# A change to a kernel

A Trainium2 kernel in raw Bass. Each change is traced through the code before it is run; then its result is given, and at the end why.

## The inputs

From the reference program:

~~~python
D_MODEL = 1024
BATCH = 1
SEQ = 256
DEPTH = 1
RMS_EPS = 1e-6
N_MIX_GROUPS = 4
GROUP_W = D_MODEL // N_MIX_GROUPS
D_MIX = N_MIX_GROUPS * GROUP_W
HGRN_HEADS = 4
HGRN_DK = GROUP_W // HGRN_HEADS
HGRN_DV = GROUP_W // HGRN_HEADS
HGRN_CHUNK = 64
S5_CH = 16
S5_GROUPS = GROUP_W // S5_CH
S5_STATE = 64
S5_DT_MIN = 1e-3
S5_DT_MAX = 1e-1
RWKV_HS = 64
RWKV_HEADS = GROUP_W // RWKV_HS
RWKV_W_LORA = 64
RWKV_A_LORA = 64
RWKV_V_LORA = 32
RWKV_G_LORA = 128
RWKV_GN_EPS = 64e-5
RWKV_SIZES = (GROUP_W, GROUP_W, GROUP_W, RWKV_W_LORA, RWKV_A_LORA, RWKV_G_LORA)
RWKV_COLS = 3 * GROUP_W + RWKV_W_LORA + RWKV_A_LORA + RWKV_G_LORA
LRU_HEADS = 4
LRU_HD = GROUP_W // LRU_HEADS
LRU_CONV = 4
LRU_C = 8.0
MOE_GROUPS = 4
MOE_PER_GROUP = 8
N_EXPERTS = MOE_GROUPS * MOE_PER_GROUP
MOE_TOPK = 2
D_EXPERT = 512
COL_SIZES = (GROUP_W, GROUP_W, GROUP_W, GROUP_W, GROUP_W, RWKV_COLS, GROUP_W, GROUP_W)
D_IN = 7 * GROUP_W + RWKV_COLS
~~~

The reference program's inputs, by name, type and shape:

~~~text
x: float32 [1, 256, 1024]
norm1_w: float32 [1, 1024]
w_in: float32 [1, 1024, 2816]
hgrn_lb_logits: float32 [1, 256]
hgrn_norm_w: float32 [1, 256]
s5_lambda_re: float32 [1, 16, 64]
s5_lambda_im: float32 [1, 16, 64]
s5_log_dt: float32 [1, 16]
s5_b_re: float32 [1, 16, 64, 16]
s5_b_im: float32 [1, 16, 64, 16]
s5_c_re: float32 [1, 16, 16, 64]
s5_c_im: float32 [1, 16, 16, 64]
s5_d: float32 [1, 256]
s5_w_glu: float32 [1, 256, 512]
rwkv_mu: float32 [1, 1024]
rwkv_w0: float32 [1, 256]
rwkv_w2: float32 [1, 64, 256]
rwkv_a0: float32 [1, 256]
rwkv_a2: float32 [1, 64, 256]
rwkv_g2: float32 [1, 128, 256]
rwkv_k_k: float32 [1, 256]
rwkv_k_a: float32 [1, 256]
rwkv_r_k: float32 [1, 256]
rwkv_v0: float32 [0, 256]
rwkv_v1: float32 [0, 256, 32]
rwkv_v2: float32 [0, 32, 256]
rwkv_ln_w: float32 [1, 256]
rwkv_ln_b: float32 [1, 256]
lru_conv_w: float32 [1, 4, 256]
lru_conv_b: float32 [1, 256]
lru_wa: float32 [1, 4, 64, 64]
lru_ba: float32 [1, 256]
lru_wx: float32 [1, 4, 64, 64]
lru_bx: float32 [1, 256]
lru_lambda: float32 [1, 256]
merge_gain: float32 [1, 1024]
w_out: float32 [1, 1024, 1024]
norm2_w: float32 [1, 1024]
moe_coarse_w: float32 [1, 1024, 4]
moe_coarse_b: float32 [1, 4]
moe_fine_w: float32 [1, 4, 1024, 8]
moe_fine_b: float32 [1, 4, 8]
moe_w_gate: float32 [1, 32, 1024, 512]
moe_w_up: float32 [1, 32, 1024, 512]
moe_w_down: float32 [1, 32, 512, 1024]
final_norm_w: float32 [1024]
~~~

## The kernel

This version passes the check below. Parts that the changes do not touch are left out, as marked.

~~~python
import math
from contextlib import ExitStack
import concourse.bass as bass
from concourse import mybir
F32 = mybir.dt.float32
I32 = mybir.dt.int32
U32 = mybir.dt.uint32
ALU = mybir.AluOpType
ACT = mybir.ActivationFunctionType
AX = mybir.AxisListType
P = 128
SEQ = 256
D_MODEL = 1024
DC = D_MODEL // P
GROUP_W = 256
NB = GROUP_W // P
TB = SEQ // P
# ... lines 18 to 24 stand in the diff
NCH = SEQ // CH
NM = NB * NCH
RW_C = math.exp(-0.5)
LEVELS = int(math.log2(CH))
HG_LEVELS = (128, 64, 32, 16, 8, 4, 2, 1)
S5_T = 8
# ... lines 31 to 40 left out
TWO_PI = 2 * math.pi
TP1 = 6.28125
TP2 = 0.0019350051879882812
TP3 = TWO_PI - TP1 - TP2
MAGIC = 12582912.0
# ... lines 46 to 60 left out
def build_layer(nc, x, xT, params, small, glu, router, w_in, w_out, norm2_w, final_w, w_gate, w_up, w_down, out, dbg=None):
    with ExitStack() as ctx:
        def sb(name, shape, dt=F32):
            return ctx.enter_context(nc.sbuf_tensor(name, shape, dt))
        def sem(name):
            return ctx.enter_context(nc.semaphore(name))
        ring = sb("ring", [P, UNITS * UNIT])
        spread = sb("spread", [P, 8192])
# ... lines 69 to 73 left out
        lxp = sb("lxp", [P, NB, SEQ + 3])
        kept = {n: sb("kept_" + n, [P, NB, SEQ]) for n in ("hf", "hq", "hi", "su", "lg", "hg")}
        kept["lx"] = lxp
        kept.update(pads)
        ident = sb("ident", [P, P])
        ones = sb("ones", [P, P])
        headsum = sb("headsum", [P, P])
        ident64 = sb("ident64", [P, CH])
        lev = sb("lev", [P, LEVELS, CH])
        m_strict = sb("m_strict", [P, CH])
        m_incl = sb("m_incl", [P, CH])
        xor_i = kept["hg"][:, 0, 0:2 * CH].rearrange("p (a b) -> p a b", a=2).bitcast(I32)
        xor_f = kept["hg"][:, 1, 0:CH]
        cst = sb("cst", [P, 8])
        state = sb("state", [P, 2, NB, CH])
        state_g = sb("state_g", [P, NB, CH])
        rhs_t = sb("rhs_t", [P, NB, CH])
# ... lines 91 to 97 stand in the diff
        iota = kept["hq"][:, 1, 0:SLOTS]
        iota32 = kept["hq"][:, 1, SLOTS:SLOTS + N_EXPERTS]
        rout = kept["hi"][:, :, :].rearrange("p a b -> p (a b)")[:, 0:DC * 36 + 36]
        banks8 = ctx.enter_context(nc.psum_tensor("banks8", [P, 8, 512], F32))
        ps = [banks8[:, i, :] for i in range(8)]
        def w(i, n=1):
            return work[:, i:i + n, :].rearrange("p a b -> p (a b)")
        def w3(i):
            return work[:, i, :].rearrange("p (a b) -> p a b", a=NB)
        def pc(name, j=0):
            a, _ = PCOL[name]
            return par[:, a + j:a + j + 1]
        def pcs(name):
            a, n = PCOL[name]
            return par[:, a:a + n]
        def sc(name):
            a, n = SCOL[name]
            return sml[:, a:a + n]
        def flat(t):
            return t[:, :, :].rearrange("p a b -> p (a b)")
# ... lines 118 to 122 left out
        s_wout = sem("s_wout")
        s_xnat = sem("s_xnat")
# ... lines 125 to 128 left out
        v_own = sem("v_own")
        a_own = sem("a_own")
        g_own = sem("g_own")
        consts = sem("consts")
# ... lines 133 to 139 left out
        proj_kept = sem("proj_kept")
# ... lines 141 to 143 left out
        lora_act = sem("lora_act")
# ... lines 145 to 147 left out
        head_mm = sem("head_mm")
        kk_max = sem("kk_max")
# ... lines 150 to 152 left out
        score_mm = sem("score_mm")
        score_kept = sem("score_kept")
        nat_mm = sem("nat_mm")
        nat_kept = sem("nat_kept")
        lev_m = sem("lev_m")
        lev_p = sem("lev_p")
        lev_pk = sem("lev_pk")
        lev_x = sem("lev_x")
        lev_xk = sem("lev_xk")
        ch_rhs = sem("ch_rhs")
        ch_rhsk = sem("ch_rhsk")
        ch_u = sem("ch_u")
        ch_uk = sem("ch_uk")
        ch_s = sem("ch_s")
        ch_sk = sem("ch_sk")
        ch_y = sem("ch_y")
        y_kept = sem("y_kept")
# ... lines 170 to 175 stand in the diff
        hg_diff = sem("hg_diff")
        hg_e = sem("hg_e")
        hg_scaled = sem("hg_scaled")
# ... lines 179 to 189 left out
        s5_dt = sem("s5_dt")
        s5_th = sem("s5_th")
        s5_trig = sem("s5_trig")
        s5_b = sem("s5_b")
        s5_bt = sem("s5_bt")
        s5_bu = sem("s5_bu")
        s5_rot = sem("s5_rot")
        s5_x = sem("s5_x")
        s5_y = sem("s5_y")
        s5_pre = sem("s5_pre")
        s5_gelu = sem("s5_gelu")
        s5_glu = sem("s5_glu")
        s5_sig = sem("s5_sig")
        lr_sp = sem("lr_sp")
        lr_xc = sem("lr_xc")
        lr_coef = sem("lr_coef")
        lr_mm = sem("lr_mm")
        lr_gates = sem("lr_gates")
        lr_ln = sem("lr_ln")
        lr_sq = sem("lr_sq")
        lr_gelu = sem("lr_gelu")
        mg_sq = sem("mg_sq")
        mg_mm = sem("mg_mm")
        mg_rstd = sem("mg_rstd")
        mixed = sem("mixed")
# ... lines 215 to 254 left out
        cosT = spread[:, 0:2048].rearrange("p (j t) -> p j t", j=S5_T)
        sinT = spread[:, 2048:4096].rearrange("p (j t) -> p j t", j=S5_T)
        s5w = [spread[:, 4096 + 1024 * i:4096 + 1024 * (i + 1)].rearrange("p (j t) -> p j t", j=4) for i in range(4)]
# ... lines 258 to 263 stand in the diff
        def mix_ap(n, b):
            t = mixT[n]
            return t[:, b, 1:SEQ + 1] if n == 2 else t[:, b, :]
        def mix3(n):
            t = mixT[n]
            return t[:, :, 1:SEQ + 1] if n == 2 else t[:, :, :]
# ... lines 270 to 273 left out
        lg = work[:, 12, 0:72].rearrange("p (b n) -> p b n", b=TB)
# ... lines 275 to 299 left out
        def _(sp):
            sp.dma_start(xs[:, :], xT).then_inc(s_x, 16)
            sp.dma_start(par[:, :], params).then_inc(s_x, 16)
            sp.dma_start(win(0), w_in[0]).then_inc(s_win[0], 16)
            sp.dma_start(sml[:, :], small).then_inc(s_small, 16)
            for n in range(1, 11):
                sp.dma_start(win(n), w_in[n]).then_inc(s_win[n], 16)
            def load_unit(u, e, first=False):
                for ab in range(2):
                    src = (wg_d, wg_d, wu_d, wu_d, wd_d, wd_d)[u]
                    sp.dma_start(unit_w(u, ab), src[e + ab, :, (u % 2) * 2048:(u % 2 + 1) * 2048]).then_inc(unit_full[u], 16)
            for u in range(UNITS):
                sp.wait_ge(proj_mm, min(2 * u + 2, 11))
                load_unit(u, 0)
            sp.dma_start(xs[:, 0:1024], glu).then_inc(s_xnat, 16)
            sp.wait_ge(s5_glu, 1)
            sp.dma_start(hN, x.rearrange("(b p) d -> p b d", p=P)).then_inc(s_xnat, 16)
            sp.dma_start(wo, w_out.rearrange("(c p) n -> p c n", p=P)).then_inc(s_wout, 16)
            sp.wait_ge(mixed, 4)
            sp.dma_start(rout, router).then_inc(s_rows, 16)
            sp.dma_start(n2w, norm2_w.partition_broadcast(P)).then_inc(s_rows, 16)
            sp.dma_start(fw, final_w.partition_broadcast(P)).then_inc(s_rows, 16)
            if dbg is not None:
                for n in range(4):
                    sp.dma_start(dbg[n], mix3(n)).then_inc(s_out, 16)
                sp.wait_ge(s_out, 64)
            with sp.Fori(1, PAIRS) as i:
                for u in range(UNITS):
                    sp.wait_ge(unit_free[u], i)
                    load_unit(u, 2 * i)
            sp.wait_ge(routed, 2)
# ... lines 331 to 343 left out
        def _(pool):
            G = nc.gpsimd
            n = [0]
            def link(ins, s=None):
                n[0] += 1
                ins.then_inc(g_own, 1)
                pool.wait_ge(g_own, n[0])
# ... lines 351 to 387 left out
        def _(pe):
# ... lines 389 to 394 left out
            for g in range(11):
# ... lines 396 to 405 left out
                if g == 2:
# ... lines 407 to 413 left out
                    for b in range(NB):
                        i = mm(ps[4][:, b * SEQ:(b + 1) * SEQ], g2[:, b * P:(b + 1) * P], pads["wag"][:, 1, 1:SEQ + 1], start=True, stop=True)
                    i.then_inc(lora_mm, 1)
                    pe.wait_ge(kk_sq, 1)
                    mm(ps[5], headsum[:, :], w(8), start=True, stop=True).then_inc(head_mm, 1)
# ... lines 419 to 426 stand in the diff
                        r = slice(64 * h, 64 * h + 64)
# ... lines 428 to 435 stand in the diff
                if k == 2:
                    pe.wait_ge(score_kept, 1)
                for m in range(NM):
                    for h in range(2):
                        r = slice(64 * h, 64 * h + 64)
                        b, c = m // NCH, m % NCH
                        src = pads["v"][r, b, 1 + c * CH:1 + (c + 1) * CH] if k == 0 else w(1 + k)[r, m * CH:(m + 1) * CH]
                        i = mm(ps[banks[k]][r, m * CH:(m + 1) * CH], src, ident64[r, :], start=True, stop=True)
                i.then_inc(nat_mm, 1)
            for l in range(LEVELS):
                pe.wait_ge(lev_m, l + 1)
                if l >= 1:
                    pe.wait_ge(lev_xk, 2 * l)
                if l == 0:
                    pe.wait_ge(score_kept, 4)
                for m in range(NM):
                    for h in range(2):
# ... lines 453 to 458 stand in the diff
                        for h in range(2):
                            r = slice(64 * h, 64 * h + 64)
                            i = mm(ps[4][r, m * CH:(m + 1) * CH], w(12)[r, m * CH:(m + 1) * CH], w(13)[r, m * CH:(m + 1) * CH], start=True, stop=True)
                    i.then_inc(lev_x, 1)
                for m in range(NM):
                    for h in range(2):
# ... lines 465 to 471 stand in the diff
                    pe.wait_ge(ch_sk, 2 * c)
                for b in range(NB):
                    m = b * NCH + c
# ... lines 475 to 480 left out
                i.then_inc(ch_rhs, 1)
                pe.wait_ge(ch_rhsk, c + 1)
# ... lines 483 to 487 left out
                i.then_inc(ch_u, 1)
                pe.wait_ge(ch_uk, c + 1)
                if c < NCH - 1:
                    for b in range(NB):
                        m = b * NCH + c
                        for h in range(2):
                            r = slice(64 * h, 64 * h + 64)
                            o = ps[5][r, b * CH:(b + 1) * CH]
# ... lines 496 to 565 stand in the diff
                for tb in range(TB):
                    i = pe.transpose(ps[5][:, tb * 256 + b * P:tb * 256 + (b + 1) * P], kept["hi"][:, b, tb * P:(tb + 1) * P], ident[:, :])
            i.then_inc(hg_vt, 1)
            pe.wait_ge(hg_vn, 1)
            for li, L in enumerate(HG_LEVELS):
                pe.wait_ge(hg_scaled, li + 1)
                if li >= 4:
                    pe.wait_ge(hg_sck, li - 3)
# ... lines 574 to 729 left out
        def _(act):
            A = nc.scalar
            n_own = [0]
            def link(ins):
                n_own[0] += 1
                ins.then_inc(a_own, 1)
                act.wait_ge(a_own, n_own[0])
            act.wait_ge(consts, 1)
            act.wait_ge(s_x, 32)
            A.activation(w(0, 2), xs[:, 0:1024], ACT.Square).then_inc(sq_act, 1)
            def inv_sqrt(src, dst, eps_col, scale, ready):
                link(A.activation(dst, src, ACT.Ln, bias=cst[:, eps_col:eps_col + 1], scale=scale))
                A.activation(dst, dst, ACT.Exp, scale=-0.5).then_inc(ready, 1)
            act.wait_ge(ms_mm, 1)
            inv_sqrt(ps[2][:, 0:SEQ], rstd[:, :], 0, 1.0 / D_MODEL, rstd1)
            def keep(g):
                name = GROUPS[g]
                act.wait_ge(proj_mm, g + 1)
                src = ps[g % 2].rearrange("p (b t) -> p b t", b=NB)
# ... lines 749 to 755 stand in the diff
            A.activation(pads["wag"][:, 1, 1:SEQ + 1], pads["wag"][:, 1, 1:SEQ + 1], ACT.Sigmoid).then_inc(wag_act, 1)
            keep(2)
            act.wait_ge(lora_mm, 1)
            for b in range(NB):
                A.activation(w3(9)[:, b, :], ps[2][:, b * SEQ:(b + 1) * SEQ], ACT.Sigmoid, bias=pc("w0", b)).then_inc(lora_act, 1)
            for b in range(NB):
                A.activation(w3(10)[:, b, :], ps[3][:, b * SEQ:(b + 1) * SEQ], ACT.Sigmoid, bias=pc("a0", b)).then_inc(lora_act, 1)
            A.copy(w(15), ps[4]).then_inc(lora_act, 1)
# ... lines 764 to 766 left out
            A.activation(w(12), w(11), ACT.Exp, scale=-RW_C).then_inc(rw_exp, 1)
            A.activation(w(13), w(11), ACT.Exp, scale=RW_C).then_inc(rw_exp, 1)
            act.wait_ge(rw_cum, 2)
            A.activation(w(14), w(9), ACT.Exp, scale=-RW_C).then_inc(rw_exp, 1)
            act.wait_ge(kk_max, 1)
            link(A.activation(w(8), w(8), ACT.Ln, scale=2.0 ** 20))
            A.activation(w(8), w(8), ACT.Exp, scale=-0.5, bias=cst[:, 1:2]).then_inc(kk_inv, 1)
# ... lines 774 to 834 stand in the diff
            A.copy(w(14), ps[5]).then_inc(hg_vn, 1)
            for k, L in enumerate(HG_LEVELS):
                act.wait_ge(hg_diff, k + 1)
                d = w(13).rearrange("p (n two l) -> p n two l", two=2, l=L)
                A.activation(d[:, :, 0, :], d[:, :, 0, :], ACT.Exp, scale=-1.0).then_inc(hg_e, 1)
                A.activation(d[:, :, 1, :], d[:, :, 1, :], ACT.Exp).then_inc(hg_e, 1)
            act.wait_ge(hg_omm, 1)
            link(A.activation(w(0), ps[2], ACT.Ln, bias=cst[:, 0:1], scale=1.0 / HEAD))
            A.activation(w(0), w(0), ACT.Exp, scale=-0.5).then_inc(hg_orstd, 1)
            merge(3)
            for tb in range(TB):
                act.wait_ge(h_ready, 2 * tb + 2)
                A.activation(w(14 + 2 * tb, 2), hN[:, tb, :], ACT.Square, accum_out=col[:, 8 + tb:9 + tb]).then_inc(n2_ss, 1)
# ... lines 848 to 877 left out
            for tb in range(TB):
                act.wait_ge(fin_ss, tb + 1)
                link(A.activation(col[:, 14 + tb:15 + tb], col[:, 12 + tb:13 + tb], ACT.Ln, bias=cst[:, 0:1], scale=1.0 / D_MODEL))
                A.activation(col[:, 14 + tb:15 + tb], col[:, 14 + tb:15 + tb], ACT.Exp, scale=-0.5).then_inc(fin_rstd, 1)
        @block.vector
        def _(dve):
            V = nc.vector
            tt, ts, stt = V.tensor_tensor, V.tensor_scalar, V.scalar_tensor_tensor
            MUL, ADD, SUB = ALU.mult, ALU.add, ALU.subtract
            count = {}
            def link(ins, s=v_own):
                count[id(s)] = count.get(id(s), 0) + 1
                ins.then_inc(s, 1)
                dve.wait_ge(s, count[id(s)])
            dve.wait_ge(s_x, 32)
            link(tt(w(2, 2), xs[:, 1024:2048], xs[:, 1024:2048], MUL), sq_dve)
# ... lines 894 to 899 stand in the diff
                for b in range(NB):
                    ins = stt(t[:, b, 1:SEQ + 1], w3(17)[:, b, :], pc("mu", mu + b), t[:, b, 1:SEQ + 1], MUL, ADD)
                    link(ins, wag_mixed if name == "wag" and b == 1 else v_own)
# ... lines 903 to 908 left out
            dve.wait_ge(proj_kept, 1)
            shift_mix("wag", 6)
            dve.wait_ge(consts, 3)
# ... lines 912 to 946 left out
            def by_chunk(t):
                return t.rearrange("p (m t) -> p m t", m=NM)
            dve.wait_ge(rw_exp, 3)
            link(stt(AR[:, :, 0, :], by_chunk(w(7)), -1.0, by_chunk(w(14)), MUL, MUL))
            for b in range(NB):
                link(tt(AR[:, b * NCH:(b + 1) * NCH, 1, :], r3[:, b, :].rearrange("p (c t) -> p c t", t=CH),
                        w3(12)[:, b, :].rearrange("p (c t) -> p c t", t=CH), MUL))
            link(V.tensor_copy(gend[:, :], by_chunk(w(12))[:, :, CH - 1]))
            link(tt(w(2), w(6), w(13), MUL))
# ... lines 956 to 1050 stand in the diff
                return (hi[:, :, 16:32].unsqueeze(3).broadcast_to([P, S5_T, 16, 16]),
                        lo[:, :, 0:16].unsqueeze(2).broadcast_to([P, S5_T, 16, 16]))
            c4, s4 = (t.rearrange("p j (a b) -> p j a b", a=16) for t in (cosT, sinT))
            tmp = spread[:, 4096:6144].rearrange("p (j a b) -> p j a b", j=S5_T, a=16)
            link(tt(c4, *outer(cs, cs), MUL))
            link(tt(tmp, *outer(sn, sn), MUL))
            link(tt(cosT, cosT, tmp.rearrange("p j a b -> p j (a b)"), SUB))
# ... lines 1058 to 1063 stand in the diff
            link(ts(S[4], S[4], -1.0, None, ADD))
            link(tt(S[5], S[1], sn[:, :, 1], MUL))
            link(tt(S[6], lr, lr, MUL))
# ... lines 1067 to 1078 left out
            dve.wait_ge(consts, 5)
# ... lines 1080 to 1083 left out
            for k, (p1, p2, op) in enumerate((("bre", "bim", SUB), ("bim", "bre", ADD))):
                link(tt(t1, by_tile(p1), S[8].unsqueeze(2).broadcast_to([P, S5_T, 16]), MUL))
                link(tt(t2, by_tile(p2), S[9].unsqueeze(2).broadcast_to([P, S5_T, 16]), MUL))
                dst = bnat[k].rearrange("p (j c) -> p j c", j=S5_T)
# ... lines 1088 to 1129 stand in the diff
            link(ts(w(17), w(0), 1e-18, None, ALU.max), hg_f)
            link(tt(hq, hq, w(13), MUL))
            link(V.tensor_copy(hf, w(1)))
# ... lines 1133 to 1135 left out
            lam = w(17)
# ... lines 1137 to 1155 left out
            for k in range(LEVELS):
                li = k + 2
                dve.wait_ge(hg_sc, li + 1)
                src = banks8[:, 2 * (li % 2):2 * (li % 2) + 2, 0:256].rearrange("p e (n t) -> p e n t", n=4)
# ... lines 1160 to 1171 left out
            link(tt(w(1), ps[6], w(2), ADD))
            link(tt(w(0), w(1), w(1), MUL), hg_osq)
            dve.wait_ge(hg_orstd, 1)
# ... lines 1175 to 1181 stand in the diff
                    dve.wait_ge(wo_mm, 2 * tb + n + 1)
                    part = hN[:, tb, n * 512:(n + 1) * 512]
                    link(tt(part, ps[2 + 2 * tb + n], part, ADD), h_ready)
# ... lines 1185 to 1190 left out
            dve.wait_ge(consts, 6)
# ... lines 1192 to 1357 left out
~~~

## The check

Each version is built for the chip and then run in the instruction-level simulator with its race detector on. The run must end, and the outputs must be finite and agree with the reference within bounds. A version can fail by a data race, a semaphore race, a deadlock, NaN or inf, wrong values, a read of memory that it has not written, or a refusal by the build. The simulator fills memory that was never written with NaN and refuses most reads of bytes that still belong to an earlier tile.

## Change 1, to the kernel above

~~~diff
--- before.py
+++ after.py
@@ -18,7 +18,7 @@
 HEAD = 64
 RMS_EPS = 1e-6
 GN_EPS = 64e-5
-GROUPS = ["wag", "k", "r", "v", "hf", "hq", "hi", "su", "lx", "lg", "hg"]
+GROUPS = ["wag", "k", "r", "v", "su", "lx", "lg", "hf", "hq", "hi", "hg"]
 FIRST_COLUMN = {"hq": 0, "hf": 256, "hi": 512, "hg": 768, "su": 1024, "r": 1280, "k": 1536, "v": 1792,
                 "wag": 2048, "lg": 2304, "lx": 2560}
 CH = 64
@@ -91,7 +91,6 @@
         u_t = sb("u_t", [P, NB, CH])
         gend = sb("gend", [P, NM])
         rstd = sb("rstd", [P, SEQ])
-        rst2 = rstd
         col = sb("col", [P, 64])
         s5c = sb("s5c", [P, 16, S5_T])
         prefix = kept["hq"][:, 0, 0:P]
@@ -170,6 +169,7 @@
         gn_mm = sem("gn_mm")
         gn_sq = sem("gn_sq")
         gn_rstd = sem("gn_rstd")
+        rw_done = sem("rw_done")
         hg_gates = sem("hg_gates")
         hg_f = sem("hg_f")
         hg_ln = sem("hg_ln")
@@ -258,6 +258,8 @@
         ang, angk = (spread[:, 6144 + 512 * i:6144 + 512 * (i + 1)].rearrange("p (r j n) -> p r j n", r=2, j=S5_T) for i in range(2))
         glu_w = xs[:, 0:1024].rearrange("p (b n) -> p b n", b=NB)
         bt_s5 = xs[:, 1024:1536].rearrange("p (k b n) -> p k b n", k=2, b=NB)
+        s5_act = s5w[2].rearrange("p j t -> p (j t)")[:, 0:512].rearrange("p (b t) -> p b t", b=NB)
+        s5_gate = s5w[3].rearrange("p j t -> p (j t)")[:, 0:512]
         bnat = [spread[:, 7680 + 256 * i:7680 + 256 * (i + 1)] for i in range(2)]
         cx = xs[:, 1536:2048].rearrange("p (k j c) -> p k j c", k=2, j=S5_T)
         mixT = [kept["hg"], kept["su"], pads["wag"], kept["lg"]]
@@ -419,8 +421,43 @@
                 if g == 4:
                     pe.wait_ge(rk_ready, 2)
                     mm(ps[6], headsum[:, :], w(4), start=True, stop=True).then_inc(head_mm, 1)
+                if g == 7:
+                    pe.wait_ge(lr_xc, 1)
+                    pe.wait_ge(lora_act, 5)
+                    pe.wait_ge(kk_max, 1)
+                    for k, name in enumerate(("lwa", "lwx")):
+                        wt = sc(name)
+                        for bb in range(NB):
+                            for h in range(2):
+                                q = slice(64 * h, 64 * h + 64)
+                                i = mm(ps[4 + k][q, bb * SEQ:(bb + 1) * SEQ], wt[q, bb * 64:(bb + 1) * 64], w3(7)[q, bb, :], start=True, stop=True)
+                    i.then_inc(lr_mm, 1)
+            def merge(n):
+                pe.wait_ge(mg_sq, n + 1)
+                if n >= 1:
+                    pe.wait_ge(mg_rstd, n)
+                for b in range(NB):
+                    i = mm(ps[7][:, 0:SEQ], ones[:, :], w(17)[:, b * SEQ:(b + 1) * SEQ], start=b == 0, stop=b == NB - 1)
+                i.then_inc(mg_mm, 1)
+            def s5_inputs(half):
+                for jj in range(4):
+                    for k in range(2):
+                        j = half * 4 + jj
+                        r = slice(32 * jj, 32 * jj + 32)
+                        i = mm(ps[(0, 1, 2, 7)[jj]][:, k * SEQ:(k + 1) * SEQ], bt_s5[r, k, j // 4, :],
+                               kept["su"][r, j // 4, :], start=True, stop=True)
+                i.then_inc(s5_bu, 1)
+            def s5_outputs(half):
+                pe.wait_ge(s5_x, half + 1)
+                for jj in range(4):
+                    j = half * 4 + jj
+                    o = ps[6][32 * jj:32 * jj + 32, half * SEQ:(half + 1) * SEQ]
+                    mm(o, cx[:, 0, j, :], s5w[0][:, jj, :], start=True, stop=False)
+                    i = mm(o, cx[:, 1, j, :], s5w[1][:, jj, :], start=False, stop=True)
+                i.then_inc(s5_y, 1)
             AR = w(0, 2).rearrange("p (m r t) -> p m r t", m=NM, r=2)
             pe.wait_ge(scaled, 1)
+            pe.wait_ge(lr_gates, 4)
             for k, src in enumerate((w(2), w(3))):
                 for m in range(NM):
                     for h in range(2):
@@ -428,8 +465,17 @@
                         i = mm(ps[2 + 2 * k + m // 4][r, (m % 4) * 128:(m % 4 + 1) * 128], src[r, m * CH:(m + 1) * CH],
                                AR[r, m, :, :].rearrange("p r t -> p (r t)"), start=True, stop=True)
                 i.then_inc(score_mm, 1)
+            pe.wait_ge(s5_b, 1)
+            pe.wait_ge(consts, 2)
+            pe.wait_ge(proj_kept, 11)
+            for k in range(2):
+                for b in range(NB):
+                    i = pe.transpose(ps[0][:, (2 * k + b) * P:(2 * k + b + 1) * P], bnat[k][:, b * P:(b + 1) * P], ident[:, :])
+            i.then_inc(s5_bu, 1)
+            merge(0)
             pe.wait_ge(head_mm, 2)
             pe.wait_ge(rk_ready, 3)
+            pe.wait_ge(mg_rstd, 1)
             pe.wait_ge(vconst, 1)
             banks = (6, 7, 2)
             for k in range(3):
@@ -453,6 +499,13 @@
                         r = slice(64 * h, 64 * h + 64)
                         i = mm(ps[3][r, m * CH:(m + 1) * CH], w(14)[r, m * CH:(m + 1) * CH], w(11)[r, m * CH:(m + 1) * CH], start=True, stop=True)
                 i.then_inc(lev_p, 1)
+                if l == 0:
+                    pe.wait_ge(s5_bt, 1)
+                    pe.wait_ge(nat_kept, 3)
+                    s5_inputs(0)
+                if l == 3:
+                    s5_outputs(0)
+                    s5_inputs(1)
                 pe.wait_ge(lev_pk, l + 1)
                 if l < LEVELS - 1:
                     for m in range(NM):
@@ -465,7 +518,7 @@
                         r = slice(64 * h, 64 * h + 64)
                         i = mm(ps[5][r, m * CH:(m + 1) * CH], w(13)[r, m * CH:(m + 1) * CH], w(12)[r, m * CH:(m + 1) * CH], start=True, stop=True)
                 i.then_inc(lev_x, 1)
-            pe.wait_ge(nat_kept, 3)
+            s5_outputs(1)
             pe.wait_ge(lev_xk, 2 * LEVELS - 1)
             for c in range(NCH):
                 if c >= 1:
@@ -496,70 +549,30 @@
                             mm(o, w(5)[r, m * CH:(m + 1) * CH], u_t[r, b, :], start=True, stop=False)
                             i = mm(o, w(6)[r, m * CH:(m + 1) * CH], w(4)[r, m * CH:(m + 1) * CH], start=False, stop=True)
                     i.then_inc(ch_s, 1)
-                if c == 0:
-                    pe.wait_ge(nat_kept, 3)
                 for b in range(NB):
                     m = b * NCH + c
                     for h in range(2):
                         r = slice(64 * h, 64 * h + 64)
-                        o = ps[6][r, m * CH:(m + 1) * CH]
+                        o = ps[0][r, m * CH:(m + 1) * CH]
                         mm(o, u_t[r, b, :], w(9)[r, m * CH:(m + 1) * CH], start=True, stop=False)
                         i = mm(o, w(4)[r, m * CH:(m + 1) * CH], w(10)[r, m * CH:(m + 1) * CH], start=False, stop=c == 0)
                         if c >= 1:
                             i = mm(o, state[r, c % 2, b, :], AR[r, m, 1, :], start=False, stop=True)
                 i.then_inc(ch_y, 1)
+                if c == 0:
+                    pe.wait_ge(s5_gelu, 1)
+                    pe.wait_ge(s_xnat, 16)
+                    for ob in range(4):
+                        for b in range(NB):
+                            i = mm(ps[1 + ob // 2][:, (ob % 2) * SEQ:(ob % 2 + 1) * SEQ], glu_w[:, b, ob * P:(ob + 1) * P],
+                                   s5_act[:, b, :], start=b == 0, stop=b == NB - 1)
+                    i.then_inc(s5_glu, 1)
+                if c == 2:
+                    merge(1)
             pe.wait_ge(y_kept, 1)
-            mm(ps[2], headsum[:, :], w(17), start=True, stop=True).then_inc(gn_mm, 1)
+            mm(ps[4], headsum[:, :], w(17), start=True, stop=True).then_inc(gn_mm, 1)
             pe.wait_ge(gn_sq, 1)
-            mm(ps[3], headsum[:, :], w(13), start=True, stop=True).then_inc(gn_mm, 1)
-            def merge(n):
-                pe.wait_ge(mg_sq, n + 1)
-                if n >= 1:
-                    pe.wait_ge(mg_rstd, n)
-                for b in range(NB):
-                    i = mm(ps[7][:, 0:SEQ], ones[:, :], w(17)[:, b * SEQ:(b + 1) * SEQ], start=b == 0, stop=b == NB - 1)
-                i.then_inc(mg_mm, 1)
-            merge(0)
-            pe.wait_ge(lr_xc, 1)
-            for k, name in enumerate(("lwa", "lwx")):
-                wt = sc(name)
-                for b in range(NB):
-                    for h in range(2):
-                        r = slice(64 * h, 64 * h + 64)
-                        i = mm(ps[4 + k][r, b * SEQ:(b + 1) * SEQ], wt[r, b * 64:(b + 1) * 64], w3(0)[r, b, :], start=True, stop=True)
-            i.then_inc(lr_mm, 1)
-            merge(1)
-            pe.wait_ge(s5_b, 1)
-            pe.wait_ge(consts, 2)
-            for k in range(2):
-                for b in range(NB):
-                    i = pe.transpose(ps[2][:, (2 * k + b) * P:(2 * k + b + 1) * P], bnat[k][:, b * P:(b + 1) * P], ident[:, :])
-            i.then_inc(s5_bu, 1)
-            pe.wait_ge(s5_bt, 1)
-            for half in range(2):
-                if half == 1:
-                    pe.wait_ge(s5_rot, 1)
-                for jj in range(4):
-                    for k in range(2):
-                        j = half * 4 + jj
-                        r = slice(32 * jj, 32 * jj + 32)
-                        i = mm(ps[2 + jj][:, k * SEQ:(k + 1) * SEQ], bt_s5[r, k, j // 4, :],
-                               kept["su"][r, j // 4, :], start=True, stop=True)
-                i.then_inc(s5_bu, 1)
-                pe.wait_ge(s5_x, half + 1)
-                for jj in range(4):
-                    j = half * 4 + jj
-                    o = ps[6][32 * jj:32 * jj + 32, half * SEQ:(half + 1) * SEQ]
-                    mm(o, cx[:, 0, j, :], s5w[0][:, jj, :], start=True, stop=False)
-                    i = mm(o, cx[:, 1, j, :], s5w[1][:, jj, :], start=False, stop=True)
-                i.then_inc(s5_y, 1)
-            pe.wait_ge(s5_gelu, 1)
-            pe.wait_ge(s_xnat, 16)
-            for ob in range(4):
-                for b in range(NB):
-                    i = mm(ps[2 + ob // 2][:, (ob % 2) * SEQ:(ob % 2 + 1) * SEQ], glu_w[:, b, ob * P:(ob + 1) * P],
-                           w3(16)[:, b, :], start=b == 0, stop=b == NB - 1)
-            i.then_inc(s5_glu, 1)
+            mm(ps[5], headsum[:, :], w(13), start=True, stop=True).then_inc(gn_mm, 1)
             merge(2)
             pe.wait_ge(hg_v, 1)
             for b in range(NB):
@@ -749,7 +762,14 @@
                 t = kept[name]
                 off = {"wag": 1, "k": 1, "r": 1, "v": 1, "lx": 3}.get(name, 0)
                 A.copy(t[:, :, off:off + SEQ], src).then_inc(proj_kept, 1)
+            link(A.activation(col[:, 0:2], pcs("lam"), ACT.Exp, scale=-1.0))
+            A.activation(s5c[:, 0, :], pcs("ldt"), ACT.Exp).then_inc(s5_dt, 1)
+            act.wait_ge(s5_th, 1)
+            A.activation(s5c[:, 1, :], s5c[:, 1, :], ACT.Exp).then_inc(s5_dt, 1)
+            A.activation(col[:, 0:2], col[:, 0:2], ACT.Ln, bias=cst[:, 3:4]).then_inc(lr_sp, 1)
             keep(0)
+            act.wait_ge(s5_th, 2)
+            A.activation(ang, ang, ACT.Sin).then_inc(s5_trig, 1)
             keep(1)
             act.wait_ge(wag_mixed, 1)
             A.activation(pads["wag"][0:64, 0, 1:SEQ + 1], pads["wag"][0:64, 0, 1:SEQ + 1], ACT.Tanh).then_inc(wag_act, 1)
@@ -774,61 +794,56 @@
             keep(5)
             keep(6)
             keep(7)
+            act.wait_ge(lr_mm, 1)
+            for b in range(NB):
+                A.activation(w3(8)[:, b, :], ps[4][:, b * SEQ:(b + 1) * SEQ], ACT.Sigmoid, bias=pc("ba", b)).then_inc(lr_gates, 1)
+            for b in range(NB):
+                A.activation(w3(9)[:, b, :], ps[5][:, b * SEQ:(b + 1) * SEQ], ACT.Sigmoid, bias=pc("bx", b)).then_inc(lr_gates, 1)
+            act.wait_ge(lr_coef, 1)
+            act.wait_ge(lr_gates, 4)
+            for b in range(NB):
+                A.activation(w3(10)[:, b, :], w3(8)[:, b, :], ACT.Tanh, scale=col[:, 2 + b:3 + b]).then_inc(lr_gates, 1)
+            for b in range(NB):
+                A.activation(w3(8)[:, b, :], w3(8)[:, b, :], ACT.Exp, scale=col[:, 4 + b:5 + b]).then_inc(lr_gates, 1)
+            A.activation(kept["lg"][:, :, :], kept["lg"][:, :, :], ACT.Gelu_apprx_tanh).then_inc(lr_gelu, 1)
             keep(8)
+            act.wait_ge(lr_ln, 1)
+            link(A.activation(w(10), w(10), ACT.Ln))
+            A.activation(w(10), w(10), ACT.Exp, scale=0.5).then_inc(lr_sq, 1)
             keep(9)
             keep(10)
+            act.wait_ge(s5_bu, 1)
+            A.copy(bt_s5.rearrange("p a b c -> p (a b c)"), ps[0]).then_inc(s5_bt, 1)
+            def merge(n):
+                act.wait_ge(mg_mm, n + 1)
+                if n:
+                    act.wait_ge(mixed, n)
+                link(A.activation(rstd[:, :], ps[7][:, 0:SEQ], ACT.Ln, bias=cst[:, 0:1], scale=1.0 / GROUP_W))
+                A.activation(rstd[:, :], rstd[:, :], ACT.Exp, scale=-0.5).then_inc(mg_rstd, 1)
+            merge(0)
             for k in range(3):
                 act.wait_ge(nat_mm, k + 1)
                 A.copy(w(4 + k), ps[(6, 7, 2)[k]]).then_inc(nat_kept, 1)
             for l in range(LEVELS):
                 act.wait_ge(lev_p, l + 1)
                 A.copy(w(13), ps[3]).then_inc(lev_pk, 1)
+            act.wait_ge(s5_pre, 1)
+            A.activation(s5_act, s5_act, ACT.Gelu_apprx_tanh).then_inc(s5_gelu, 1)
+            act.wait_ge(s5_glu, 1)
+            A.activation(s5_gate, ps[2], ACT.Sigmoid).then_inc(s5_sig, 1)
+            merge(1)
             act.wait_ge(ch_y, NCH)
-            A.copy(w(17), ps[6]).then_inc(y_kept, 1)
+            A.copy(w(17), ps[0]).then_inc(y_kept, 1)
             act.wait_ge(gn_mm, 2)
-            link(A.activation(w(14), ps[3], ACT.Ln, bias=cst[:, 2:3], scale=1.0 / HEAD))
+            link(A.activation(w(14), ps[5], ACT.Ln, bias=cst[:, 2:3], scale=1.0 / HEAD))
             A.activation(w(14), w(14), ACT.Exp, scale=-0.5).then_inc(gn_rstd, 1)
-            def merge(n):
-                act.wait_ge(mg_mm, n + 1)
-                link(A.activation(rst2[:, :], ps[7][:, 0:SEQ], ACT.Ln, bias=cst[:, 0:1], scale=1.0 / GROUP_W))
-                A.activation(rst2[:, :], rst2[:, :], ACT.Exp, scale=-0.5).then_inc(mg_rstd, 1)
-            merge(0)
-            link(A.activation(col[:, 0:2], pcs("lam"), ACT.Exp, scale=-1.0))
-            A.activation(col[:, 0:2], col[:, 0:2], ACT.Ln, bias=cst[:, 3:4]).then_inc(lr_sp, 1)
-            act.wait_ge(lr_mm, 1)
-            for b in range(NB):
-                A.activation(w3(1)[:, b, :], ps[4][:, b * SEQ:(b + 1) * SEQ], ACT.Sigmoid, bias=pc("ba", b)).then_inc(lr_gates, 1)
-            for b in range(NB):
-                A.activation(w3(2)[:, b, :], ps[5][:, b * SEQ:(b + 1) * SEQ], ACT.Sigmoid, bias=pc("bx", b)).then_inc(lr_gates, 1)
-            act.wait_ge(lr_coef, 1)
-            act.wait_ge(lr_gates, 4)
-            for b in range(NB):
-                A.activation(w3(3)[:, b, :], w3(1)[:, b, :], ACT.Tanh, scale=col[:, 2 + b:3 + b]).then_inc(lr_gates, 1)
-            for b in range(NB):
-                A.activation(w3(1)[:, b, :], w3(1)[:, b, :], ACT.Exp, scale=col[:, 4 + b:5 + b]).then_inc(lr_gates, 1)
-            act.wait_ge(lr_ln, 1)
-            link(A.activation(w(3), w(3), ACT.Ln))
-            A.activation(w(3), w(3), ACT.Exp, scale=0.5).then_inc(lr_sq, 1)
-            A.activation(kept["lg"][:, :, :], kept["lg"][:, :, :], ACT.Gelu_apprx_tanh).then_inc(lr_gelu, 1)
-            merge(1)
-            A.activation(s5c[:, 0, :], pcs("ldt"), ACT.Exp).then_inc(s5_dt, 1)
-            act.wait_ge(s5_th, 1)
-            A.activation(s5c[:, 1, :], s5c[:, 1, :], ACT.Exp).then_inc(s5_dt, 1)
-            act.wait_ge(s5_th, 2)
-            A.activation(ang, ang, ACT.Sin).then_inc(s5_trig, 1)
-            act.wait_ge(s5_bu, 1)
-            A.copy(bt_s5.rearrange("p a b c -> p (a b c)"), ps[2]).then_inc(s5_bt, 1)
-            act.wait_ge(s5_pre, 1)
-            A.activation(w(16), w(16), ACT.Gelu_apprx_tanh).then_inc(s5_gelu, 1)
-            act.wait_ge(s5_glu, 1)
-            A.activation(w(15), ps[3], ACT.Sigmoid).then_inc(s5_sig, 1)
+            merge(2)
+            act.wait_ge(rw_done, 1)
             for name, slot in (("hq", 13), ("hi", 14)):
                 A.activation(w(slot), flat(kept[name]), ACT.Sigmoid).then_inc(hg_gates, 1)
-            act.wait_ge(mg_rstd, 2)
             A.activation(w(0), flat(kept["hf"]), ACT.Sigmoid).then_inc(hg_gates, 1)
             A.activation(w(1), flat(kept["hf"]), ACT.Sigmoid, scale=-1.0).then_inc(hg_gates, 1)
             A.activation(w(2), flat(kept["hg"]), ACT.Sigmoid).then_inc(hg_gates, 1)
-            merge(2)
             act.wait_ge(hg_f, 1)
             A.activation(w(17), w(17), ACT.Ln).then_inc(hg_ln, 1)
             act.wait_ge(hg_vt, 1)
@@ -894,6 +909,24 @@
             dve.wait_ge(rstd1, 1)
             for c in range(DC):
                 link(stt(xT_t[:, c, :], xT_t[:, c, :], pc("norm1", c), rstd[:, :], MUL, MUL), xn_ready)
+            dve.wait_ge(s5_dt, 1)
+            lr, li = pcs("lr"), pcs("li")
+            link(tt(s5c[:, 1, :], lr, s5c[:, 0, :], MUL), s5_th)
+            th, kf = s5c[:, 2, :], s5c[:, 3, :]
+            link(tt(th, li, s5c[:, 0, :], MUL))
+            def reduce_angle(a, k):
+                link(ts(k, a, 1.0 / TWO_PI, MAGIC, MUL, ADD))
+                link(ts(k, k, -MAGIC, None, ADD))
+                for part in (TP1, TP2, TP3):
+                    link(stt(a, k, -part, a, MUL, ADD))
+            reduce_angle(th, kf)
+            dve.wait_ge(consts, 4)
+            for r in range(2):
+                link(tt(ang[:, r, :, :], ang[:, r, :, :], th.unsqueeze(2).broadcast_to([P, S5_T, 32]), MUL))
+            link(ts(ang[:, 1, :, :], ang[:, 1, :, :], math.pi / 2, None, ADD))
+            af = ang.rearrange("p r j n -> p (r j n)")
+            reduce_angle(af, angk.rearrange("p r j n -> p (r j n)"))
+            link(ts(af, af, 3.141592, -3.141592, ALU.min, ALU.max), s5_th)
             def shift_mix(name, mu):
                 t = pads[name]
                 link(tt(w3(17), t[:, :, 0:SEQ], t[:, :, 1:SEQ + 1], SUB))
@@ -956,95 +989,23 @@
             link(tt(w(3), w(5), w(13), MUL), scaled)
             dve.wait_ge(head_mm, 2)
             link(tt(w3(16), ps[6].rearrange("p (b t) -> p b t", b=NB), v3, MUL), rk_ready)
-            for k in range(2):
-                dve.wait_ge(score_mm, k + 1)
-                for q in range(2):
-                    src = ps[2 + 2 * k + q].rearrange("p (m r t) -> p m r t", m=4, r=2)
-                    ms = slice(4 * q, 4 * q + 4)
-                    link(tt(by_chunk(w(7 + k))[:, ms, :], src[:, :, 0, :], m_strict[:, :].unsqueeze(1).broadcast_to([P, 4, CH]), MUL))
-                    link(tt(by_chunk(w(9 + k))[:, ms, :], src[:, :, 1, :], m_incl[:, :].unsqueeze(1).broadcast_to([P, 4, CH]), MUL), score_kept)
-            link(V.tensor_copy(by_chunk(w(11)), ident64[:, :].unsqueeze(1).broadcast_to([P, NM, CH])))
-            link(V.tensor_copy(by_chunk(w(12)), ident64[:, :].unsqueeze(1).broadcast_to([P, NM, CH])))
-            for l in range(LEVELS):
-                link(tt(by_chunk(w(14)), by_chunk(w(7)), lev[:, l, :].unsqueeze(1).broadcast_to([P, NM, CH]), MUL), lev_m)
-                if l < LEVELS - 1:
-                    dve.wait_ge(lev_x, 2 * l + 1)
-                    link(tt(w(11), ps[4], w(11), ADD), lev_xk)
-                    dve.wait_ge(lev_x, 2 * l + 2)
-                else:
-                    dve.wait_ge(lev_x, 2 * l + 1)
-                link(tt(w(12), ps[5], w(12), ADD), lev_xk)
-            gend3 = gend[:, :].rearrange("p (b c) -> p b c", b=NB)
-            for c in range(NCH):
-                if 1 <= c < NCH - 1:
-                    for b in range(NB):
-                        link(ts(state_g[:, b, :], state[:, c % 2, b, :], gend3[:, b, c:c + 1], None, MUL))
-                dve.wait_ge(ch_rhs, c + 1)
-                link(V.tensor_copy(rhs_t[:, :, :].rearrange("p b t -> p (b t)"), ps[3][:, 0:P]), ch_rhsk)
-                dve.wait_ge(ch_u, c + 1)
-                link(V.tensor_copy(u_t[:, :, :].rearrange("p b t -> p (b t)"), ps[4][:, 0:P]), ch_uk)
-                if c < NCH - 1:
-                    dve.wait_ge(ch_s, c + 1)
-                    for b in range(NB):
-                        nxt, src, g = state[:, (c + 1) % 2, b, :], ps[5][:, b * CH:(b + 1) * CH], gend3[:, b, c:c + 1]
-                        link(ts(nxt, src, g, None, MUL) if c == 0 else stt(nxt, src, g, state_g[:, b, :], MUL, ADD), ch_sk)
-            dve.wait_ge(gn_mm, 1)
-            link(stt(w(17), ps[2], -1.0 / HEAD, w(17), MUL, ADD))
-            link(tt(w(13), w(17), w(17), MUL), gn_sq)
-            dve.wait_ge(gn_rstd, 1)
-            link(tt(w(17), w(17), w(14), MUL))
-            for b in range(NB):
-                link(ts(w3(17)[:, b, :], w3(17)[:, b, :], pc("ln_w", b), pc("ln_b", b), MUL, ADD))
-            link(tt(w(17), w(17), w(16), ADD))
-            link(tt(mix3(2), w3(17), w3(15), MUL))
-            def merge(n, k):
+            def merge_square(k):
                 link(tt(w3(17), mix3(k), mix3(k), MUL), mg_sq)
+            def merge_scale(n, k):
                 dve.wait_ge(mg_rstd, n + 1)
                 for b in range(NB):
-                    link(stt(mix_ap(k, b), mix_ap(k, b), pc("gain", 2 * k + b), rst2[:, :], MUL, MUL), mixed if b else v_own)
-            merge(0, 2)
-            dve.wait_ge(proj_kept, 9)
-            for b in range(NB):
-                link(ts(w3(0)[:, b, :], lxp[:, b, 0:SEQ], pc("conv", b), pc("conv_b", b), MUL, ADD))
+                    link(stt(mix_ap(k, b), mix_ap(k, b), pc("gain", 2 * k + b), rstd[:, :], MUL, MUL), mixed if b else v_own)
+            dve.wait_ge(proj_kept, 6)
+            dve.wait_ge(head_mm, 2)
+            for b in range(NB):
+                link(ts(w3(7)[:, b, :], lxp[:, b, 0:SEQ], pc("conv", b), pc("conv_b", b), MUL, ADD))
             for j in range(1, 4):
                 for b in range(NB):
-                    link(stt(w3(0)[:, b, :], lxp[:, b, j:j + SEQ], pc("conv", 2 * j + b), w3(0)[:, b, :], MUL, ADD),
+                    link(stt(w3(7)[:, b, :], lxp[:, b, j:j + SEQ], pc("conv", 2 * j + b), w3(7)[:, b, :], MUL, ADD),
                          lr_xc if (j, b) == (3, 1) else v_own)
             dve.wait_ge(lr_sp, 1)
             link(ts(col[:, 2:4], col[:, 0:2], 8.0, None, MUL))
             link(ts(col[:, 4:6], col[:, 0:2], -8.0, None, MUL), lr_coef)
-            dve.wait_ge(lr_gates, 6)
-            link(ts(w(3), w(3), 1e-18, None, ALU.max))
-            link(ts(w(4), w(3), 1.0, None, ADD))
-            link(V.reciprocal(w(4), w(4)))
-            link(stt(w(3), w(3), 2.0, w(4), MUL, MUL), lr_ln)
-            link(tt(w(2), w(2), w(0), MUL))
-            dve.wait_ge(lr_gates, 8)
-            link(V.memset(w3(1)[:, 1, 0:1], 0.0))
-            dve.wait_ge(lr_sq, 1)
-            link(tt(w(4), w(2), w(3), MUL))
-            link(V.tensor_tensor_scan(w(5), w(1), w(4), 0.0, MUL, ADD))
-            dve.wait_ge(lr_gelu, 1)
-            link(tt(flat(kept["lg"]), flat(kept["lg"]), w(5), MUL))
-            merge(1, 3)
-            dve.wait_ge(s5_dt, 1)
-            lr, li = pcs("lr"), pcs("li")
-            link(tt(s5c[:, 1, :], lr, s5c[:, 0, :], MUL), s5_th)
-            th, kf = s5c[:, 2, :], s5c[:, 3, :]
-            link(tt(th, li, s5c[:, 0, :], MUL))
-            def reduce_angle(a, k):
-                link(ts(k, a, 1.0 / TWO_PI, MAGIC, MUL, ADD))
-                link(ts(k, k, -MAGIC, None, ADD))
-                for part in (TP1, TP2, TP3):
-                    link(stt(a, k, -part, a, MUL, ADD))
-            reduce_angle(th, kf)
-            dve.wait_ge(consts, 4)
-            for r in range(2):
-                link(tt(ang[:, r, :, :], ang[:, r, :, :], th.unsqueeze(2).broadcast_to([P, S5_T, 32]), MUL))
-            link(ts(ang[:, 1, :, :], ang[:, 1, :, :], math.pi / 2, None, ADD))
-            af = ang.rearrange("p r j n -> p (r j n)")
-            reduce_angle(af, angk.rearrange("p r j n -> p (r j n)"))
-            link(ts(af, af, 3.141592, -3.141592, ALU.min, ALU.max), s5_th)
             dve.wait_ge(s5_trig, 1)
             sn, cs = ang[:, 0, :, :], ang[:, 1, :, :]
             def outer(hi, lo):
@@ -1058,6 +1019,12 @@
             link(tt(s4, *outer(sn, cs), MUL))
             link(tt(tmp, *outer(cs, sn), MUL))
             link(tt(sinT, sinT, tmp.rearrange("p j a b -> p j (a b)"), ADD))
+            dve.wait_ge(lr_gates, 6)
+            link(ts(w(10), w(10), 1e-18, None, ALU.max))
+            link(ts(w(13), w(10), 1.0, None, ADD))
+            link(V.reciprocal(w(13), w(13)))
+            link(stt(w(10), w(10), 2.0, w(13), MUL, MUL), lr_ln)
+            link(tt(w(9), w(9), w(7), MUL))
             dve.wait_ge(s5_dt, 2)
             S = [s5c[:, k, :] for k in range(16)]
             link(tt(S[4], S[1], cs[:, :, 1], MUL))
@@ -1088,42 +1055,101 @@
                 for h in range(2):
                     r = slice(64 * h, 64 * h + 64)
                     link(tt(dst[r, :, 16 * h:16 * h + 16], t1[r], t2[r], op))
+            dve.wait_ge(lr_gates, 8)
+            link(V.memset(w3(8)[:, 1, 0:1], 0.0))
+            dve.wait_ge(lr_sq, 1)
+            link(tt(w(13), w(9), w(10), MUL))
+            link(V.tensor_tensor_scan(w(14), w(8), w(13), 0.0, MUL, ADD))
+            dve.wait_ge(lr_gelu, 1)
+            link(tt(flat(kept["lg"]), flat(kept["lg"]), w(14), MUL))
+            merge_square(3)
             dve.wait_ge(proj_kept, 11)
             link(V.memset(cx, 0.0))
             for h in range(2):
                 r = slice(64 * h, 64 * h + 64)
                 link(V.tensor_copy(cx[r, 0, :, 16 * h:16 * h + 16], by_tile("cre")[r]))
                 link(ts(cx[r, 1, :, 16 * h:16 * h + 16], by_tile("cim")[r], -1.0, None, MUL), s5_b if h else v_own)
-            for half in range(2):
+            for k in range(2):
+                dve.wait_ge(score_mm, k + 1)
+                for q in range(2):
+                    src = ps[2 + 2 * k + q].rearrange("p (m r t) -> p m r t", m=4, r=2)
+                    ms = slice(4 * q, 4 * q + 4)
+                    link(tt(by_chunk(w(7 + k))[:, ms, :], src[:, :, 0, :], m_strict[:, :].unsqueeze(1).broadcast_to([P, 4, CH]), MUL))
+                    link(tt(by_chunk(w(9 + k))[:, ms, :], src[:, :, 1, :], m_incl[:, :].unsqueeze(1).broadcast_to([P, 4, CH]), MUL), score_kept)
+            def s5_states(half, part):
                 j0 = half * 4
                 C4, S4 = cosT[:, j0:j0 + 4, :], sinT[:, j0:j0 + 4, :]
-                dve.wait_ge(s5_bu, half + 2)
-                if half:
-                    dve.wait_ge(s5_y, 1)
-                br, bi = banks8[:, 2:6, 0:SEQ], banks8[:, 2:6, SEQ:2 * SEQ]
-                link(tt(s5w[0], br, C4, MUL))
-                link(tt(s5w[2], bi, S4, MUL))
-                link(tt(s5w[1], bi, C4, MUL))
-                link(tt(s5w[3], br, S4, MUL), s5_rot)
-                link(tt(s5w[0], s5w[0], s5w[2], ADD))
-                link(tt(s5w[1], s5w[1], s5w[3], SUB))
-                for jj in range(4):
-                    mag = s5c[:, 1, j0 + jj:j0 + jj + 1].broadcast_to([P, SEQ])
-                    link(V.tensor_tensor_scan(s5w[2][:, jj, :], mag, s5w[0][:, jj, :], 0.0, MUL, ADD))
-                    link(V.tensor_tensor_scan(s5w[3][:, jj, :], mag, s5w[1][:, jj, :], 0.0, MUL, ADD))
-                link(tt(s5w[0], s5w[2], C4, MUL))
-                link(tt(s5w[1], s5w[2], S4, MUL))
-                link(tt(s5w[2], s5w[3], S4, MUL))
-                link(tt(s5w[0], s5w[0], s5w[2], SUB))
-                link(tt(s5w[3], s5w[3], C4, MUL))
-                link(tt(s5w[1], s5w[1], s5w[3], ADD), s5_x)
+                if part == 0:
+                    dve.wait_ge(s5_bu, half + 2)
+                    if half:
+                        dve.wait_ge(s5_y, 1)
+                    for jj in range(4):
+                        bank = ps[(0, 1, 2, 7)[jj]]
+                        for out_k, in_k, tab_ in ((0, 0, C4), (2, 1, S4), (1, 1, C4), (3, 0, S4)):
+                            ins = tt(s5w[out_k][:, jj, :], bank[:, in_k * SEQ:(in_k + 1) * SEQ], tab_[:, jj, :], MUL)
+                            link(ins, s5_rot if (jj, out_k) == (3, 3) else v_own)
+                    link(tt(s5w[0], s5w[0], s5w[2], ADD))
+                    link(tt(s5w[1], s5w[1], s5w[3], SUB))
+                if part == 1:
+                    for jj in range(4):
+                        mag = s5c[:, 1, j0 + jj:j0 + jj + 1].broadcast_to([P, SEQ])
+                        link(V.tensor_tensor_scan(s5w[2][:, jj, :], mag, s5w[0][:, jj, :], 0.0, MUL, ADD))
+                        link(V.tensor_tensor_scan(s5w[3][:, jj, :], mag, s5w[1][:, jj, :], 0.0, MUL, ADD))
+                    link(tt(s5w[0], s5w[2], C4, MUL))
+                    link(tt(s5w[1], s5w[2], S4, MUL))
+                if part == 2:
+                    link(tt(s5w[2], s5w[3], S4, MUL))
+                    link(tt(s5w[0], s5w[0], s5w[2], SUB))
+                    link(tt(s5w[3], s5w[3], C4, MUL))
+                    link(tt(s5w[1], s5w[1], s5w[3], ADD), s5_x)
+            link(V.tensor_copy(by_chunk(w(11)), ident64[:, :].unsqueeze(1).broadcast_to([P, NM, CH])))
+            link(V.tensor_copy(by_chunk(w(12)), ident64[:, :].unsqueeze(1).broadcast_to([P, NM, CH])))
+            for l in range(LEVELS):
+                link(tt(by_chunk(w(14)), by_chunk(w(7)), lev[:, l, :].unsqueeze(1).broadcast_to([P, NM, CH]), MUL), lev_m)
+                if l == 0:
+                    merge_scale(0, 3)
+                s5_states(l // 3, l % 3)
+                if l < LEVELS - 1:
+                    dve.wait_ge(lev_x, 2 * l + 1)
+                    link(tt(w(11), ps[4], w(11), ADD), lev_xk)
+                    dve.wait_ge(lev_x, 2 * l + 2)
+                else:
+                    dve.wait_ge(lev_x, 2 * l + 1)
+                link(tt(w(12), ps[5], w(12), ADD), lev_xk)
             dve.wait_ge(s5_y, 2)
             for b in range(NB):
-                link(stt(w3(16)[:, b, :], kept["su"][:, b, :], pc("s5d", b), ps[6][:, b * SEQ:(b + 1) * SEQ], MUL, ADD),
+                link(stt(s5_act[:, b, :], kept["su"][:, b, :], pc("s5d", b), ps[6][:, b * SEQ:(b + 1) * SEQ], MUL, ADD),
                      s5_pre if b else v_own)
-            dve.wait_ge(s5_sig, 1)
-            link(tt(flat(kept["su"]), ps[2], w(15), MUL))
-            merge(2, 1)
+            gend3 = gend[:, :].rearrange("p (b c) -> p b c", b=NB)
+            for c in range(NCH):
+                if 1 <= c < NCH - 1:
+                    for b in range(NB):
+                        link(ts(state_g[:, b, :], state[:, c % 2, b, :], gend3[:, b, c:c + 1], None, MUL))
+                dve.wait_ge(ch_rhs, c + 1)
+                link(V.tensor_copy(rhs_t[:, :, :].rearrange("p b t -> p (b t)"), ps[3][:, 0:P]), ch_rhsk)
+                dve.wait_ge(ch_u, c + 1)
+                link(V.tensor_copy(u_t[:, :, :].rearrange("p b t -> p (b t)"), ps[4][:, 0:P]), ch_uk)
+                if c < NCH - 1:
+                    dve.wait_ge(ch_s, c + 1)
+                    for b in range(NB):
+                        nxt, src, g = state[:, (c + 1) % 2, b, :], ps[5][:, b * CH:(b + 1) * CH], gend3[:, b, c:c + 1]
+                        link(ts(nxt, src, g, None, MUL) if c == 0 else stt(nxt, src, g, state_g[:, b, :], MUL, ADD), ch_sk)
+                if c == 1:
+                    dve.wait_ge(s5_sig, 1)
+                    link(tt(flat(kept["su"]), ps[1], s5_gate, MUL))
+                    merge_square(1)
+            merge_scale(1, 1)
+            dve.wait_ge(gn_mm, 1)
+            link(stt(w(17), ps[4], -1.0 / HEAD, w(17), MUL, ADD))
+            link(tt(w(13), w(17), w(17), MUL), gn_sq)
+            dve.wait_ge(gn_rstd, 1)
+            link(tt(w(17), w(17), w(14), MUL), rw_done)
+            for b in range(NB):
+                link(ts(w3(17)[:, b, :], w3(17)[:, b, :], pc("ln_w", b), pc("ln_b", b), MUL, ADD))
+            link(tt(w(17), w(17), w(16), ADD))
+            link(tt(mix3(2), w3(17), w3(15), MUL))
+            merge_square(2)
+            merge_scale(2, 2)
             dve.wait_ge(hg_gates, 5)
             hq, hf, hi, hg = (flat(kept[n]) for n in ("hq", "hf", "hi", "hg"))
             link(tt(hi, hi, w(14), MUL), hg_v)
@@ -1175,7 +1201,8 @@
             link(tt(w(1), w(1), w(0), MUL))
             for b in range(NB):
                 link(stt(kept["hg"][:, b, :], w3(1)[:, b, :], pc("hnorm", b), kept["hg"][:, b, :], MUL, MUL))
-            merge(3, 0)
+            merge_square(0)
+            merge_scale(3, 0)
             dve.wait_ge(s_xnat, 32)
             for tb in range(TB):
                 for n in range(2):
~~~

### Trace

1. The diff in order.
   - `GROUPS`: the projection order puts su, lx, lg at 4, 5, 6 and hf, hq, hi, hg at 7 to 10.
   - `rst2` goes; semaphore `rw_done` comes.
   - New views `s5_act` and `s5_gate` over `s5w[2]` and `s5w[3]`, that is, over `spread`.
   - PE: LRU gate matmuls at g == 7 (banks 4, 5); S5 transposes in bank 0; `merge(0)` before the nat matmuls; S5 inputs (banks 0, 1, 2, 7) and outputs (bank 6) inside the level loop; y in bank 0; the GLU matmuls (banks 1, 2) at c == 0; `merge(1)` at c == 2; group norm in banks 4, 5.
   - ACT: S5 and LRU work moves early; `s5_gate` takes the sigmoid; `merge` gains a `mixed` wait.
   - DVE: angles early, LRU in `w(7)` to `w(10)`, `w(13)`, `w(14)`, S5 in six parts over the levels, merges split in two.
   - The SP queue and the `wo` view have no hunk.

2. Projection order. `win(n)` follows `w_in[n]`; the host packing is left out. The keep indices moved consistently: the convolution needs lx, which is `keep(5)`, and DVE has `dve.wait_ge(proj_kept, 6)`. That closes.

3. Can g == 7 deadlock? PE waits `lr_xc`, which needs `proj_kept` 6 and `head_mm` 2. The second `head_mm` increment is at g == 4, and the keep of group 5 is behind a projection already issued. ACT runs `keep(7)` before `act.wait_ge(lr_mm, 1)`. Whether group 7's own matmuls precede the new block is in left-out lines, but the new block stands after the other per-group additions and `keep(7)` is not among its prerequisites. No cycle follows.

4. Banks 4 and 5 at g == 7. Bank 4 was copied by ACT under `lora_act` 5, bank 5 was read before `kk_max`; both are waited. The scores overwrite them later behind `pe.wait_ge(lr_gates, 4)`, the four sigmoids that read them. Closed.

5. LRU slots. `w(7)` is last read by the AR product before the convolution on DVE, each step linked. ACT writes `w(8)` only after `lr_mm`, hence after `lr_xc`. The scan reads `w(8)` after `lr_gates` 8, and the score copies to `w(7)` to `w(10)` follow on DVE. `w(14)` and `w(13)` are free after `scaled`. Closed.

6. Early angles. DVE waits `s5_dt` 1, increments `s5_th` to 1, then to 2; ACT gives exp, waits 1, gives exp, then after `keep(0)` waits 2. DVE also waits `consts` 4; Pool's lines are left out, so its own waits before that count cannot be checked. The printed side has no cycle.

7. Banks in the level loop. Transposes use bank 0 after `proj_kept` 11, and ACT copies them before `s5_bt`. The nat matmul k = 2 takes bank 2 behind `score_kept` 1, whose first increment is q = 0, exactly bank 2. `s5_inputs(0)` takes banks 0, 1, 2, 7 after `nat_kept` 3. `merge(0)` on bank 7 is consumed by `mg_rstd` 1 before nat reuses it. `s5_inputs(1)` follows `s5_x` 1, which follows all the DVE bank reads. Closed.

8. Level loop trips, LEVELS = 6. At l = 0 DVE signals `lev_m`, runs `merge_scale(0, 3)`, then waits `s5_bu` 2, which PE gives after `lev_p` of l = 0. At l = 2, part 2 sets `s5_x` to 1 before DVE waits `lev_x`. At l = 3 PE waits `s5_x` 1, gives `s5_y` 1 and `s5_bu` 3; DVE waits exactly those. At l = 5 part 2 sets `s5_x` 2 and PE's `s5_outputs(1)` after the loop is served. Closed. Bank 6 keeps the first half's columns under the second half's start flags, since by the Trainium skill's PSUM page `first_mm` clears bits, not data.

9. Chunk loop. c = 0: PE gives `ch_y`, waits `s5_gelu`, which needs `s5_pre`, given by DVE before its chunk loop. It then multiplies into banks 1 and 2 and increments `s5_glu`. ACT then does the sigmoid. DVE waits `s5_sig` at the end of c = 1, so `mg_sq` 2 arrives before PE's c == 2 `merge(1)`. ACT reaches `y_kept` after `merge(1)`, so `w(17)` has been read by PE. No cycle.

10. Who else uses the bytes of `s5_gate`? `s5w[3]` is `spread[:, 7168:8192]`, so `s5_gate` is `spread[:, 7168:7680]`, and `s5_act` is `spread[:, 6144:6656]`. SP says:
   `sp.wait_ge(s5_glu, 1)`, then the `hN` load, then `sp.dma_start(wo, w_out.rearrange("(c p) n -> p c n", p=P))`.
   Nothing waits between the two loads. `wo` is 8 chunks of 1024, 8192 floats a partition, 32 KiB.

11. Where is `wo`? Its defining line is left out, but the printed sizes limit it. Six units of two 2048-float halves make `ring` 24576 floats, 96 KiB, already holding the first expert weights when `wo` is loaded. `spread` is 32 KiB, `xs` at least 8 KiB (2048 floats), `work` at least 36 KiB (slots 0 to 17 of 512 floats), the six kept buffers 12 KiB, `pads` and `lxp` about 10 KiB. That is 194 KiB before constants, parameters and small weights. The Trainium skill's SBUF page gives about 208 KiB usable, so another 32 KiB buffer does not fit. `work` is still live in the RWKV and HGRN parts, and `xs` is too small. The only buffer of 8192 floats free by then is `spread`, of exactly that size. So `wo` covers all of `spread`, columns 7168 to 7680 included.

12. Before the change that load was safe: at `s5_glu` the S5 tables were finished, the activated input was in `w(16)` and the gate in `w(15)`. After it, `s5_act` is last read by the GLU matmuls, which `s5_glu` covers. The gate is not covered: `act.wait_ge(s5_glu, 1)` then `A.activation(s5_gate, ps[2], ACT.Sigmoid)`, and DVE reads `s5_gate` after `s5_sig`. SP and ACT are released by the same increment, and no semaphore goes from `s5_sig` or the DVE read to SP. The DMA write of `spread[:, 7168:7680]` is unordered with an ACT write and a DVE read.

13. Remaining places. `hN` after `s5_glu`: if it lies over `xs`, `glu_w`, `bt_s5` and `cx` have all been read by PE matmuls earlier in order. HGRN sigmoids into `w(13)`, `w(14)` wait `rw_done`, after the last read of `w(14)`. `rstd` rewrites wait `mixed`. These close.

14. Ranking. No deadlock or bank clash shows earlier in the printed lines. The unordered `wo` load against `s5_gate` holds on every schedule, since nothing orders it, and the race detector should report it before any output is compared. If the DMA landed in between, the gate or the output weights would be wrong as well, but the race comes first. The one unseen fact is the placement of `wo`, which the space sum forces onto `spread`. The forecast is a data race.

Verdict before the run: it fails with a data race (chance of passing: 7 in 100).

### Result

The version failed with a data race.

~~~text
RaceCondition: Single-core race (core 0)
WRITE(spread) without proper synchronization with prior op WRITE(spread) which is Activation instruction #56, but this WRITE is only synchronized with Activation instructions through #55. The current op is SDMA packets on HWDGE queue of SP (qSPDynamicHW) engines 0,1,2,3,4,5,6,7,8,9,10,11,12,13,14,15 (#28 on engine 0).
Prior Instruction I-1635 : ACT Activation wait:S[s5_glu]>=1 out=[dt.float32@spread_set+7168:[[8192, 128], [1, 512]]] in=[dt.float32@banks8_set+1024:[[4096, 128], [1, 512]], 0, 1, 0] func=ActivationFunctionType.Sigmoid  update:S[s5_sig]++1
Current Instruction I-87 :  SP DMACopy out=[dt.float32@spread_set:[[8192, 128], [1024, 8], [1, 1024]]] in=[dt.float32@in_w_out_set:[[1024, 128], [131072, 8], [1, 1024]]] queue=qSPDynamicHW mode=Copy oob_is_err=True cce_op=AluOpType.bypass single_packet=False ant_dge_precooked=True  update:S[s_wout]+=16
~~~

## Trying a fix

Step 12 found this fault. I-87 is the `wo` load on SP, over all of `spread`; I-1635, Activation #56, writes the gate at 7168 to 7679. `s5_glu` orders SP only through #55. The load must follow DVE's gate read as well, which `mg_sq` 2 proves.

~~~diff
--- before.py
+++ after.py
@@ -317,4 +317,5 @@
             sp.wait_ge(s5_glu, 1)
             sp.dma_start(hN, x.rearrange("(b p) d -> p b d", p=P)).then_inc(s_xnat, 16)
+            sp.wait_ge(mg_sq, 2)
             sp.dma_start(wo, w_out.rearrange("(c p) n -> p c n", p=P)).then_inc(s_wout, 16)
             sp.wait_ge(mixed, 4)
~~~

`merge_square(3)` gives `mg_sq` 1 and `merge_square(1)` gives 2, after DVE has waited for the linked gate product; that product follows `s5_sig`. Both gate accesses therefore precede the load. Later increments come from the same linked DVE stream, so the count is safe. Nothing before count 2 needs `wo`, and the `hN` load stays ahead, so no cycle appears. The remaining risk is a fault in the later HGRN part that the race hid. Chance of passing: 88 in 100.

The patched version passed the check.

The patched version passed, so the check found no second fault behind the race; it was not run on a chip. The patch cures the fault: the wait holds the `wo` load behind both gate accesses. It also waits for `merge_square(1)`, one product more than needed, and gives up the load's overlap with the sigmoid and the gate product. An increment on the gate product itself would also do; no run tested that. The lines that read `wo` are left out, so "Nothing before count 2 needs `wo`" could not be read from the printed code; that the patched run ended bears it out.

## Why change 1 failed

Different engines are ordered only through semaphores, as the Trainium skill's architecture overview states, and the message shows the load on SP's DMA queue synchronized with Activation only through #55. The same SP wait sufficed before the change because the gate lay in `w(15)`, outside `spread`. `s5_act` moved too, but its last readers are the GLU matmuls that raise `s5_glu`. A chip could take weights as gate values, or lose weights to the gate (not run).

The trace in hindsight. The forecast of a data race was right, and step 12 decided it. Step 11 placed `wo` from a left-out line, by a space sum (96 + 32 + 8 + 36 + 12 + 10 = 194 KiB); the message confirms the placement. Step 13 is false in "`rstd` rewrites wait `mixed`": `merge(0)` skips that wait under `if n:`. It is ordered instead by `mg_mm` 1, which follows `mg_sq` 1 and so the linked DVE reads of the first `rstd`. Step 13 also rested on an "if" about `hN`; step 4's read of bank 5 and step 6's `consts` lean on left-out lines. The patched version's pass agrees with all three but shows none of those lines. Step 1 puts all S5 outputs inside the level loop; `s5_outputs(1)` stands after it, as step 8 has it. Step 14 says too much in "The one unseen fact": by steps 3 and 6, other left-out lines also had to hold no earlier fault.

To carry over. When a temporary moves into a buffer that a DMA or another engine later refills, check that what orders the refill comes after the temporary's last write and last read, not only after the step that used to end the buffer's life.
